# A change to a kernel

A Trainium2 kernel in raw Bass. Each change is traced through the code before it is run; then its result is given, and at the end why.

## The inputs

From the reference program:

~~~python
D_MODEL = 1024
BATCH = 1
SEQ = 512
DEPTH = 1
SSD_HEADDIM = 64
SSD_HEADS = 24
SSD_INNER = SSD_HEADS * SSD_HEADDIM
SSD_GROUPS = 4
SSD_STATE = 128
SSD_CONV = 5
SSD_CHUNK = 128
SSD_BC = 2 * SSD_GROUPS * SSD_STATE
XBC_DIM = SSD_INNER + SSD_BC
S5_GROUP = 16
S5_WIDTH = 768
S5_GROUPS = S5_WIDTH // S5_GROUP
S5_STATE = 64
N_BRANCHES = 2
IN_COLS = SSD_INNER + XBC_DIM + 2 * SSD_HEADS + S5_WIDTH + N_BRANCHES * D_MODEL
SPLITS = (SSD_INNER, SSD_INNER + XBC_DIM, SSD_INNER + XBC_DIM + 2 * SSD_HEADS,
          SSD_INNER + XBC_DIM + 2 * SSD_HEADS + S5_WIDTH)
N_EXPERTS = 16
EXPERT_FF = 2816
CAPACITY_FACTOR = 2
DEEPNORM_ALPHA = (2.0 * DEPTH) ** 0.25
DEEPNORM_BETA = (8.0 * DEPTH) ** -0.25
LN_EPS = 1e-5
RMS_EPS = 1e-5
F32 = jnp.float32
kernel_name = "hybrid_ssd_s5_ec_moe_deepnorm"
~~~

The reference program's inputs, by name, type and shape:

~~~text
x: float32 [1, 512, 1024]
w_in: float32 [1, 1024, 6960]
conv_w: float32 [1, 5, 2560]
conv_b: float32 [1, 2560]
ssd_a_log_f: float32 [1, 24]
ssd_a_log_b: float32 [1, 24]
ssd_dt_bias_f: float32 [1, 24]
ssd_dt_bias_b: float32 [1, 24]
ssd_d: float32 [1, 24]
ssd_norm_g: float32 [1, 1536]
w_out_ssd: float32 [1, 1536, 1024]
s5_a_re_f: float32 [1, 48, 64]
s5_a_im_f: float32 [1, 48, 64]
s5_log_step_f: float32 [1, 48]
s5_a_re_b: float32 [1, 48, 64]
s5_a_im_b: float32 [1, 48, 64]
s5_log_step_b: float32 [1, 48]
s5_b_re: float32 [1, 48, 64, 16]
s5_b_im: float32 [1, 48, 64, 16]
s5_c_re: float32 [1, 48, 16, 64]
s5_c_im: float32 [1, 48, 16, 64]
s5_d: float32 [1, 768]
w_glu_a: float32 [1, 768, 1024]
w_glu_b: float32 [1, 768, 1024]
w_o: float32 [1, 1024, 1024]
ln1_g: float32 [1, 1024]
ln1_b: float32 [1, 1024]
w_router: float32 [1, 1024, 16]
w_e1: float32 [1, 16, 1024, 2816]
w_e3: float32 [1, 16, 1024, 2816]
w_e2: float32 [1, 16, 2816, 1024]
ln2_g: float32 [1, 1024]
ln2_b: float32 [1, 1024]
~~~

## The kernel

This version passes the check below. Parts that the changes do not touch are left out, as marked.

~~~python
from contextlib import ExitStack
import numpy as np
import concourse.bass as bass
from concourse import mybir
F32 = mybir.dt.float32
ALU = mybir.AluOpType
ACT = mybir.ActivationFunctionType
AX = mybir.AxisListType
P = 128
D_MODEL, SEQ = 1024, 512
KT = D_MODEL // P
TT = SEQ // P
# ... lines 13 to 22 left out
NC = SEQ // T
PARAMS = 22
QB = 4
NQ = GP // QB
COL_Z, COL_XBC = 0, INNER
COL_DT = COL_XBC + XBC
COL_U = COL_DT + 2 * HEADS
COL_GA = COL_U + S5_W
# ... lines 31 to 38 stand in the diff
TWO_PI = 2 * np.pi
PI_1 = 6.28125
PI_2 = float(np.float32(np.floor((TWO_PI - PI_1) * 2 ** 22) / 2 ** 22))
PI_3 = float(np.float32(TWO_PI - PI_1 - PI_2))
ROUND = 12582912.0
PI_LIM = 3.1415925
class Space:
    def __init__(self, arena, at, end):
        self.arena, self.at, self.end = arena, at, end
    def take(self, *shape, parts=P):
        n = int(np.prod(shape))
        v = self.arena[0:parts, self.at:self.at + n]
        self.at += n
        assert self.at <= self.end, (self.at, self.end)
        if len(shape) > 1:
            names = "abcdef"[:len(shape)]
            v = v.rearrange(f"p ({' '.join(names)}) -> p {' '.join(names)}", **dict(zip(names, shape)))
        return v
class Steps:
    def __init__(self, eng, sem):
        self.eng, self.sem, self.n = eng, sem, 0
    def done(self, ins):
        ins.then_inc(self.sem, 1)
        self.n += 1
        return ins
    def wait(self):
        self.eng.wait_ge(self.sem, self.n)
# ... lines 66 to 68 left out
def last(ap, n):
    s = list(ap.shape)
    return ap.unsqueeze(len(s)).to_broadcast(s + [n])
def mid2(ap, n):
    return ap.unsqueeze(2).to_broadcast([ap.shape[0], ap.shape[1], n, ap.shape[2]])
def first(ap, n):
    return ap.unsqueeze(1).to_broadcast([ap.shape[0], n, ap.shape[1]])
def weight_slices():
    s = [("w_in", 0, KT, COL_U + P * U_SLICES[i], P * (U_SLICES[i + 1] - U_SLICES[i])) for i in range(3)]
    s += [("w_in", 0, KT, COL_DT, 2 * HEADS)]
    s += [("w_in", 0, KT, c0 + 512 * n, 512) for n in range(2) for c0 in (COL_GA, COL_GB)]
    s += [("w_in", 0, KT, COL_XBC + 512 * i, 512) for i in range(XBC // 512)]
    s += [("w_in", 0, KT, COL_Z + GI * g, GI) for g in range(GROUPS)]
    for n in range(2):
        s += [("glu_b", 0, 6, 512 * n, 512), ("glu_a", 0, 6, 512 * n, 512),
# ... lines 84 to 91 stand in the diff
    GATES = 4 * TT
    EARLY = 2
    gates_before = [EARLY] + [min(GATES, EARLY + 4 + 2 * q) for q in range(NQ)]
    FIRST_MIX = FIRST_Z + GROUPS
    NW = 2
    w_dram = {"w_in": A["w_in"][0], "w_out": A["w_out_ssd"][0], "glu_a": A["w_glu_a"][0],
              "glu_b": A["w_glu_b"][0], "w_o": A["w_o"][0]}
    u_dram = nc.dram_tensor("u_scratch", (S5_W, T, NC), F32, kind="Internal").ap()
    y_dram = nc.dram_tensor("y_scratch", (S5_W, T, NC), F32, kind="Internal").ap()
    g_dram = nc.dram_tensor("gate_scratch", (4, P, TT, 512), F32, kind="Internal").ap()
    toep_dram = nc.dram_tensor("toeplitz_scratch", (S5_W, (2 * T - 1) * S5_K), F32, kind="Internal").ap()
    with ExitStack() as ctx:
        WORDS = 53200
        arena = ctx.enter_context(nc.sbuf_tensor("arena", [P, WORDS], F32))
        ps = ctx.enter_context(nc.psum_tensor("ps", [P, 8, 512], F32))
        def sem(name):
            return ctx.enter_context(nc.semaphore(name))
        C = Space(arena, 0, 2300)
        ident, m_le, m_gt, m_ge, m_lt, ones = (C.take(P) for _ in range(6))
        chunk_no = C.take(NC)
        slot_no = C.take(CAP)
# ... lines 113 to 117 left out
        da, w_end, e_cs, e_all = (C.take(TT, 2 * HEADS) for _ in range(4))
        C0 = C.at
        W0 = WORDS - NW * KT * 512
        wring = Space(arena, W0, WORDS).take(NW, KT, 512)
        R = Space(arena, C0, W0)
        xT = R.take(KT, SEQ)
        ysT = R.take(S5_W // P, SEQ)
        yT_at = R.at
        uT = ysT
        S = Space(arena, R.at, W0)
        x_nat = S.take(TT, D_MODEL)
# ... lines 129 to 141 left out
        toep = S.take(QB, 2 * T - 1, S5_K, parts=2 * S5_K)
        eye2, d_diag, d_col = S.take(S5_K, parts=32), S.take(GP, S5_K, parts=32), S.take(GP, parts=32)
# ... lines 144 to 147 left out
        zr, zi, t1, t2, sr, si = (S.take(QB, NC) for _ in range(6))
        E = Space(arena, S.at, W0)
        b_raw, c_nat = E.take(2, GP, S5_K), E.take(GP // 8, 2, P)
        par_raw = E.take(6, P, parts=GP)
        ls_raw = E.take(2, 2, parts=GP)
        vec_a, vec_b, vec_d = E.take(P, parts=120), E.take(P, parts=INNER // P), E.take(2 * S5_K, parts=GP)
# ... lines 154 to 159 left out
        S = Space(arena, yT_at, W0)
        yT = S.take(INNER // P, SEQ)
        mix_at = S.at
        xs = S.take(TT, INNER)
        bn = S.take(TT, GROUPS * P)
        bT, cT = S.take(GROUPS, SEQ), S.take(GROUPS, SEQ)
        zg_odd, zg_even = S.take(TT, GI), S.take(TT, GI)
        zg = (zg_even, zg_odd)
        ty5 = Space(arena, S.at - TT * GI, W0).take(S5_W // P, SEQ)
# ... lines 169 to 172 left out
        S2 = Space(arena, S.at, W0)
        xraw = S2.take(4, SEQ + CONV - 1)
        cacc = S2.take(4, SEQ)
        xc = S2.take(4, SEQ)
        S = Space(arena, S.at, W0)
        dmat, uf, emat, gmat = S.take(HG, P), S.take(HG, P), S.take(HG, P), S.take(2, HG, P)
        S = Space(arena, S2.at - 4 * SEQ, W0)
        rhs_f, rhs_b = S.take(HG, P), S.take(HG, P)
        S = Space(arena, mix_at, W0)
# ... lines 182 to 184 left out
        RING = 12 * 2048
        S = Space(arena, max(S.at, C0 + RING), W0)
        mix = S.take(TT, D_MODEL)
        mixT = S.take(2, KT, P)
        mix_end = S.at
        x_res = S.take(TT, D_MODEL)
        h = S.take(TT, D_MODEL)
        lnrow = S.take(2, D_MODEL)
        stats, mv = S.take(2, 6), S.take(TT, 4)
        w_r = S.take(KT, EXPERTS)
        hT = S.take(KT, P)
# ... lines 196 to 213 stand in the diff
        sin_done v_ready w_ready rot_angle rot_sin rot_ready gate_ps gate_copied g_stored sg_loaded bd_ready
        toep_ps toep_built toep_stored toep_loaded wT_ps wT_copied F_ps F_read par_ready conv_tap sel_built
        tab_ready X_ready y5_ps y5_copied y5_stored yT5_loaded ysT_ready slice_used dve_step act_step
        pool_step m_cleared maps_cleared xbc_ps xbc_raw conv_done silu_done nat_ps nat_copied z_ps z_silu
        xw_ready st_ps carried cb_ps segm_ps segm_exp mats_ready g_ready yd_ps y_read gate_ready rms_sqrt
# ... lines 219 to 233 stand in the diff
            for c in range(TT):
                sp.dma_start(x_nat[:, c], A["x"][0][P * c:P * c + P]).then_inc(x_loaded[c], 16)
            def released(i):
                if i < FIRST_GATE:
                    return (s.u_ps, U_SLICES[i + 1]) if i < 3 else (s.dt_ps, 1)
                if i < FIRST_XBC:
                    return s.gate_ps, TT * (i - FIRST_GATE + 1)
# ... lines 241 to 244 left out
                half, j = divmod(i - FIRST_MIX, 4)
# ... lines 246 to 248 left out
            def slices(i0, i1):
                for i in range(i0, i1):
                    name, k0, nk, c0, w = SL[i]
                    if i >= NW:
                        sp.wait_ge(*released(i - NW))
                    src = w_rows[name].rearrange("(k p) n -> p k n", p=P)[:, k0:k0 + nk, c0:c0 + w]
                    sp.dma_start(wring[:, i % NW, 0:nk, 0:w], src).then_inc(slice_loaded[i % NW], 16)
            def toeplitz_blocks(q):
                sp.wait_ge(s.toep_built, q + 1)
                sp.dma_start(toep_dram.rearrange("(g j) w -> j g w", j=2 * S5_K)[:, QB * q:QB * q + QB, :],
                             toep.rearrange("p g i k -> p g (i k)")).then_inc(s.toep_stored, 16)
                sp.wait_ge(s.toep_stored, 16 * (q + 1))
                for b in range(2):
                    for t in range(T):
                        r0 = b * T * S5_K + t * S5_K
                        src = toep_dram.rearrange("(g b j) w -> b j g w", b=2, j=S5_K)[
                            b, :, QB * q:QB * q + QB, (T - 1 - t) * S5_K:(2 * T - 1 - t) * S5_K]
                        sp.dma_start(M[r0:r0 + S5_K, QB * q:QB * q + QB, b * T * S5_K:(b + 1) * T * S5_K], src).then_inc(s.toep_loaded, 16)
            def y_to_dram(q):
                sp.wait_ge(s.y5_copied, q + 1)
                for b in range(2):
                    for t in range(T):
                        r0 = b * T * S5_K + t * S5_K
                        dst = y_dram.rearrange("(g b k) t c -> b t k g c", b=2, k=S5_K)[b, t, :, QB * q:QB * q + QB, :]
                        sp.dma_start(dst, y5[r0:r0 + S5_K].rearrange("p (g c) -> p g c", g=QB)).then_inc(s.y5_stored, 16)
            slices(0, FIRST_GATE + 1)
            sp.wait_ge(s.u_stored, 16 * (S5_W // P))
            for b in range(2):
                for t in range(T):
                    r0 = b * T * S5_K + t * S5_K
                    sp.dma_start(U[r0:r0 + S5_K], u_dram.rearrange("(g b j) s c -> b s j g c", b=2, j=S5_K)[b, t]).then_inc(s.u_loaded, 16)
            slices(FIRST_GATE + 1, FIRST_GATE + 2)
            sp.wait_ge(s.m_cleared, 1)
# ... lines 282 to 291 left out
            sp.wait_ge(s.gate_ready, (GROUPS - 1) * TT)
            sp.wait_ge(s.y5_stored, 16 * 2 * T * NQ)
            sp.dma_start(ty5, y_dram.rearrange("(n p) t c -> p n (t c)", p=P)).then_inc(s.yT5_loaded, 16)
            slices(FIRST_MIX + 1, FIRST_MIX + 2)
            sp.wait_ge(s.yt_copied, 3 * GROUPS * TT)
            sp.wait_ge(s.g_stored, 16 * GATES)
            for half in range(2):
                for j in range(2):
                    sp.dma_start(sg[:, half, j], g_dram[2 * half + j]).then_inc(s.sg_loaded, 16)
            slices(FIRST_MIX + 2, len(SL))
            sp.wait_ge(s.mix_ps, 1)
            sp.dma_start(x_res, A["x"][0].rearrange("(t p) d -> p t d", p=P)).then_inc(s.xres_loaded, 16)
            for i, name in enumerate(("ln1_g", "ln1_b")):
# ... lines 305 to 325 stand in the diff
            sp.wait_ge(s.out_stored, 16 * TT)
        def state_maps(eng, n, tmp, q):
            if q >= 1:
                eng.wait_ge(s.bd_ready, q)
            gs = slice(QB * q, QB * q + QB)
            tmp = [x.rearrange("p (g i k) -> p g i k", g=QB, k=S5_K) for x in tmp]
            for d in range(2):
                powers = pt[:, 1, :, 0, gs, 1:] if d == 0 else pt[:, 0, :, 1, gs, 0:T]
                b_re, b_im = (mid2(bbar[:, d, r, gs, :], T) for r in range(2))
                p_re, p_im = (last(powers[:, r], S5_K) for r in range(2))
                o = [wc[:, :, d, r, :].rearrange("p g (i k) -> p g i k", k=S5_K) for r in range(2)]
                for t, (x, y) in enumerate(((p_re, b_re), (p_im, b_im), (p_re, b_im), (p_im, b_re))):
# ... lines 338 to 340 left out
                ins = eng.tensor_tensor(o[1], tmp[2], tmp[3], ALU.add)
# ... lines 342 to 348 left out
        def _(pool):
# ... lines 350 to 352 left out
            for m, step, op in ((ident, 1, ALU.is_equal), (m_le, 1, ALU.is_ge), (m_gt, -1, ALU.is_gt), (m_ge, -1, ALU.is_ge), (m_lt, 1, ALU.is_gt)):
# ... lines 354 to 357 left out
            pool.iota(slot_no, pattern=[[1, CAP]], base=1, channel_multiplier=0,
# ... lines 359 to 362 left out
            pool.wait_ge(s.xT_ps, KT)
            pool.memset(vbd, 0.0).then_inc(s.maps_cleared, 1)
            def tables(q, d):
# ... lines 366 to 371 left out
                for k in range(LEVELS):
                    m = 2 ** k
                    re, im = (last(rot[:, r, k, d, gs], m) for r in range(2))
                    tmp = [pool_tmp[:, i, 0:QB * m].rearrange("p (g c) -> p g c", g=QB) for i in range(4)]
                    for t, (x, y) in enumerate(((c, re), (sn, im), (c, im), (sn, re))):
# ... lines 377 to 379 left out
                    ins = pool.tensor_tensor(sn[:, :, m:2 * m], tmp[2], tmp[3], ALU.add)
# ... lines 381 to 391 left out
            for i in range(GROUPS * TT):
# ... lines 393 to 398 left out
                pool.tensor_tensor(rhs_b, first(m_ge, HG), last(da[:, c, b], P), ALU.mult).then_inc(s.mats_ready, 1)
# ... lines 400 to 405 left out
                pool.tensor_tensor(dmat, dmat, uf, ALU.add).then_inc(s.mats_ready, 1)
        @block.scalar
        def _(act):
            n = Steps(act, s.act_step)
            def f(out, in_, func, **kw):
                return act.activation(out, in_, func, **kw)
# ... lines 412 to 438 left out
            for c in range(S5_W // P):
                act.wait_ge(s.u_ps, c + 1)
                f(uT[:, c, :].rearrange("p (s c) -> p c s", s=T), ps[:, c % 2, :].rearrange("p (c s) -> p c s", s=T),
                  ACT.Copy).then_inc(s.u_copied, 1)
# ... lines 443 to 496 left out
            for q in range(NQ):
                for j in range(QB):
# ... lines 499 to 502 left out
                    f(wT[:, i % 2].rearrange("p a b -> p (a b)"), ps[:, 5 + i % 2, :], ACT.Copy).then_inc(s.wT_copied, 1)
# ... lines 504 to 510 left out
            for b in range(XBC // 512 + 1):
                for j in range(4):
                    i = 4 * b + j
                    if i < 20:
# ... lines 515 to 517 left out
                        f(xraw[:, j, 2:2 + SEQ], ps[:, i % 2, :], ACT.Copy).then_inc(s.xbc_raw, 1)
                for j in range(4):
                    i = 4 * (b - 1) + j
                    if 0 <= i < 16:
                        act.wait_ge(s.nat_ps, i + 1)
                        src = ps[:, 2 + i % 2, :].rearrange("p (c w) -> p c w", c=TT)
                        dst = xs[:, :, P * i:P * i + P] if i < 12 else bn[:, :, P * (i - 12):P * (i - 11)]
                        f(dst, src, ACT.Copy).then_inc(s.nat_copied, 1)
                for j in range(4):
                    i = 4 * b + j
                    if i < 20:
# ... lines 529 to 534 left out
                        dst = xc[:, j, :] if i < 12 else (bT[:, i - 12, :] if i < 16 else cT[:, i - 16, :])
                        f(dst, cacc[:, j, :], ACT.Silu).then_inc(s.silu_done, 1)
            def z_gate(g, c):
# ... lines 538 to 540 left out
                f(zg[g % 2][:, c, :], ps[:, int(g * TT + c == 1), 0:GI], ACT.Silu).then_inc(s.z_silu, 1)
# ... lines 542 to 556 left out
            for i in range(GROUPS * TT):
                g, c = divmod(i, TT)
# ... lines 559 to 564 left out
                if i + Z_AHEAD < GROUPS * TT:
                    z_gate(*divmod(i + Z_AHEAD, TT))
                elif c == TT - 2:
                    act.wait_ge(s.yT5_loaded, 16)
                    for k in range(S5_W // P):
                        f(ysT[:, k, :].rearrange("p (c s) -> p c s", s=T), ty5[:, k, :].rearrange("p (s c) -> p c s", s=T),
                          ACT.Copy).then_inc(s.ysT_ready, 1)
# ... lines 572 to 580 left out
            def mix_transposed(c):
                for j in range(2):
                    act.wait_ge(s.mixT_ps, 2 * c + j + 1)
                    if c >= 2:
                        act.wait_ge(s.wo_ps, 2 * (c - 1))
                    f(mixT[:, c % 2, 4 * j:4 * j + 4, :].rearrange("p a b -> p (a b)"), ps[:, 2 * j, :], ACT.Copy).then_inc(s.mixT_copied, 1)
# ... lines 587 to 589 left out
            def h_transposed(c):
                for j in range(2):
# ... lines 592 to 594 left out
                    f(hT[:, 4 * j:4 * j + 4, :].rearrange("p a b -> p (a b)"), ps[:, 1, :], ACT.Copy).then_inc(s.hT_copied, 1)
                f(acc[:, c, :], h[:, c, :], ACT.Copy, scale=ALPHA).then_inc(s.acc_init, 1)
# ... lines 597 to 603 left out
            act.wait_ge(s.h_ready, TT)
            for i, name in enumerate(("ln2_g", "ln2_b")):
                act.dma_start(lnrow[:, i, :], A[name][0].partition_broadcast(P)).then_inc(s.ln_loaded, 16)
            act.wait_ge(s.max_ready, 1)
            for c in range(TT):
                r = f(ex_t[:, c, :], logit[:, c, :], ACT.Exp, bias=sm[:, 1, c:c + 1], accum_out=sm[:, 2, c:c + 1])
            r.then_inc(s.rexp_done, 1)
            act.wait_ge(s.affT_ps, 1)
# ... lines 612 to 633 stand in the diff
        def _(pe):
            def mm(out, lhsT, rhs, a, z):
                return pe.matmul(out, lhsT, rhs, start=a, stop=z)
            used = [0]
            def slice_wait():
                i = used[0]
                pe.wait_ge(slice_loaded[i % NW], 16 * (i // NW + 1))
# ... lines 641 to 648 left out
            for i in range(2 * TT):
                c, j = divmod(i, 2)
# ... lines 651 to 653 left out
                for k in range(4):
                    r = pe.transpose(ps[:, i % 2, P * k:P * k + P], x_nat[:, c, P * (4 * j + k):P * (4 * j + k + 1)], ident)
                r.then_inc(s.xT_ps, 1)
            def parameters_transposed():
                pe.wait_ge(s.params_loaded, 16 * PARAMS)
                pe.wait_ge(s.ls_filled, 1)
                for r in range(2):
                    for q in range(GP // 8):
                        pe.transpose(ps[:, 2 + r, P * q:P * q + P], c_nat[:, q, r, :], ident)
                for i in range(6):
                    pe.transpose(ps[:, 4, GP * i:GP * i + GP], par_raw[:, i, :], ident[0:GP, 0:GP])
                pe.transpose(ps[:, 4, 144:264], vec_a, ident[0:120, 0:120])
                pe.transpose(ps[:, 4, 264:276], vec_b, ident[0:12, 0:12])
                pe.transpose(ps[0:2 * S5_K, 4, 276:300], vec_d, ident[0:GP, 0:GP]).then_inc(s.vec_ps, 1)
            pe.wait_ge(s.xT_copied, KT)
            for i in range(S5_W // P):
# ... lines 670 to 675 left out
                for k in range(KT):
                    r = mm(ps[:, i % 2, :], w[:, k, P * (i - i0):P * (i - i0) + P], xT[:, k, :], k == 0, k == KT - 1)
                r.then_inc(s.u_ps, 1)
            w = slice_wait()
            for c in range(TT):
                for k in range(KT):
                    r = mm(ps[:, 5, 48 * c:48 * c + 48], xT[:, k, P * c:P * c + P], w[:, k, 0:48], k == 0, k == KT - 1)
            r.then_inc(s.dt_ps, 1)
            gate_w = [None]
            def gate(t, bank):
# ... lines 686 to 688 left out
                for k in range(KT):
                    r = mm(ps[:, bank, :], xT[:, k, P * c:P * c + P], gate_w[0][:, k, :], k == 0, k == KT - 1)
# ... lines 691 to 698 left out
            mm(ps[:, 6, 0:8 * H].rearrange("p (c h) -> p c h", c=TT), ones, da, True, True).then_inc(s.seg_ps, 1)
            def toeplitz(q):
# ... lines 701 to 704 left out
                for d in range(2):
                    i0 = 0 if d == 0 else S5_K
                    for g in range(QB):
                        at = (d * QB + g) * 64
# ... lines 709 to 759 left out
            for b in range(XBC // 512 + 1):
# ... lines 761 to 771 left out
                for j in range(4):
                    i = 4 * (b - 1) + j
                    if 0 <= i < 16:
# ... lines 775 to 777 left out
                        src = xc[:, j, :] if i < 12 else bT[:, i - 12, :]
# ... lines 779 to 788 left out
            def added_states(g, j):
                for d, c in ((0, j), (1, TT - 1 - j)):
# ... lines 791 to 794 left out
                    mm(ps[:, 6 + d, 0:GI], bn[:, c, P * g:P * g + P], xw[:, d, :], True, True).then_inc(s.st_ps, 1)
            def scores_and_segments(i):
# ... lines 797 to 800 left out
                mm(ps[:, 4, 0:P], bT[:, g, q], cT[:, g, q], True, True).then_inc(s.cb_ps, 1)
# ... lines 802 to 859 left out
            for m in range(6):
# ... lines 861 to 870 left out
                for half in range(halves):
                    w = slice_wait()
                    for c in range(TT):
                        if half == 0 and m >= 2:
                            pe.wait_ge(*before(m - 2, c))
                        for kk in range(nk):
                            r = mm(ps[:, m_bank[m % 2][c], :], lhs[:, nk * half + kk, P * c:P * c + P], w[:, kk, :],
                                   half == 0 and kk == 0, half == halves - 1 and kk == nk - 1)
                        if half == halves - 1:
                            r.then_inc(s.mix_ps, 1)
                        elif c == TT - 1:
                            r.then_inc(s.slice_used, 1)
            w_o = []
            def mix_transposed(c):
                pe.wait_ge(s.mix_ready, TT + c + 1)
# ... lines 886 to 889 left out
                for j in range(2):
                    for k in range(4):
                        kk = 4 * j + k
                        r = pe.transpose(ps[:, 2 * j, P * k:P * k + P], mix[:, c, P * kk:P * kk + P], ident)
                    r.then_inc(s.mixT_ps, 1)
            def out_product(c):
# ... lines 896 to 900 left out
                for j in range(2):
                    if c == 0:
                        w_o.append(slice_wait())
                    for k in range(KT):
                        r = mm(ps[:, o_bank[c % 2][j], :], mixT[:, c % 2, k, :], w_o[j][:, k, :], k == 0, k == KT - 1)
                    r.then_inc(s.wo_ps, 1)
            def router(c):
                pe.wait_ge(s.h_ready, c + 1)
                for j in range(2):
                    if 2 * c + j >= 1:
                        pe.wait_ge(s.hT_copied, 2 * c + j)
                    for k in range(4):
                        kk = 4 * j + k
                        r = pe.transpose(ps[:, 1, P * k:P * k + P], h[:, c, P * kk:P * kk + P], ident)
# ... lines 915 to 917 left out
                for k in range(KT):
                    r = mm(ps[:, 5, EXPERTS * c:EXPERTS * c + EXPERTS], hT[:, k, :], w_r[:, k, :], k == 0, k == KT - 1)
                r.then_inc(s.logit_ps, 1)
            for c in range(TT + 3):
                if 3 <= c:
                    router(c - 3)
                if c < TT:
# ... lines 925 to 934 stand in the diff
            r.then_inc(s.affT_ps, 1)
            pe.wait_ge(s.slotT_ready, 1)
# ... lines 937 to 1009 stand in the diff
            tt, ts, stt = dve.tensor_tensor, dve.tensor_scalar, dve.scalar_tensor_tensor
            def reduce_phase(out, x, k, tmp, ready=None):
                n.link(ts(k, x, 1.0 / TWO_PI, ROUND, ALU.mult, ALU.add))
                n.link(ts(k, k, -ROUND, None, ALU.add))
                n.link(stt(tmp, k, -PI_1, x, ALU.mult, ALU.add))
                n.link(stt(out, k, -PI_2, tmp, ALU.mult, ALU.add))
                n.link(stt(tmp, k, -PI_3, out, ALU.mult, ALU.add))
# ... lines 1017 to 1022 left out
            def cmul(o_re, o_im, a_re, a_im, b_re, b_im, t):
# ... lines 1024 to 1028 left out
                n.link(tt(o_im, t[2], t[3], ALU.add))
            def maps(q):
# ... lines 1031 to 1037 left out
                for d in range(2):
# ... lines 1039 to 1041 left out
                    p_re, p_im = (last(powers[:, r], S5_K) for r in range(2))
                    for t, (x, y) in enumerate(((p_re, c_re), (p_im, c_im), (p_re, c_im), (p_im, c_re))):
# ... lines 1044 to 1054 left out
            for i in range(2 * TT):
                c, j = divmod(i, 2)
# ... lines 1057 to 1060 left out
            for d in range(2):
                r = dve.tensor_copy(par_raw[:, 3 * d + 2, :].rearrange("g (b p) -> g b p", b=2), last(ls_raw[:, d, :], S5_P))
# ... lines 1063 to 1140 left out
            ts(rot_flat[0], rot_flat[0], 1.0, None, ALU.add).then_inc(s.rot_ready, 1)
# ... lines 1142 to 1149 left out
            def toeplitz_rows(q):
# ... lines 1151 to 1158 left out
                tt(o[:, :, T - 1, :], o[:, :, T - 1, :], k[:, 0, :, 0, :], ALU.add).then_inc(s.toep_built, 1)
# ... lines 1160 to 1233 left out
            def carry(g, j):
                for d, c in ((0, j), (1, TT - 1 - j)):
# ... lines 1236 to 1238 left out
                    if j:
# ... lines 1240 to 1243 left out
                        tt(to, to, ps[:, 6 + d, 0:GI], ALU.add).then_inc(s.carried, 1)
# ... lines 1245 to 1261 left out
            for i in range(GROUPS * TT):
# ... lines 1263 to 1280 left out
                tt(y0, y0, ps[:, 5, 0:GI], ALU.add).then_inc(s.y_read, 1)
# ... lines 1282 to 1295 left out
            for hf in range(2):
# ... lines 1297 to 1304 left out
                for c in range(TT):
                    o = mix[:, c, cs]
                    dve.wait_ge(s.mix_ps, TT * (3 * hf + 2) + c + 1)
                    if hf or c:
                        dve.wait_ge(s.mix_ready, TT * hf + c)
# ... lines 1310 to 1312 left out
                    tt(o, o, tmix, ALU.add).then_inc(s.mix_ready, 1)
# ... lines 1314 to 1320 left out
            def normed(out, c):
                return stt(out, out, mv[:, c, 3:4], lnrow[:, 1, :], ALU.mult, ALU.add)
            dve.wait_ge(s.xres_loaded, 16)
            dve.wait_ge(s.ln_loaded, 32)
            for c in range(TT):
                for j in range(2):
                    dve.wait_ge(s.wo_ps, 2 * c + j + 1)
                    r = stt(x_res[:, c, 512 * j:512 * j + 512], x_res[:, c, 512 * j:512 * j + 512], ALPHA,
                            ps[:, o_bank[c % 2][j], :], ALU.mult, ALU.add)
# ... lines 1330 to 1338 left out
            lg = ps[:, 5, 0:TT * EXPERTS].rearrange("p (c e) -> p c e", c=TT)
            n.done(dve.tensor_copy(logit, lg))
            n.link(dve.tensor_reduce(sm[:, 0, :], lg, AX.X, ALU.max))
            ts(sm[:, 1, :], sm[:, 0, :], -1.0, None, ALU.mult).then_inc(s.max_ready, 1)
            dve.wait_ge(s.rexp_done, 1)
            n.link(dve.reciprocal(sm[:, 3, :], sm[:, 2, :]))
            tt(aff, ex_t, last(sm[:, 3, :], EXPERTS), ALU.mult).then_inc(s.aff_ready, 1)
            dve.wait_ge(s.affT_copied, 1)
            for r in range(CAP // 8):
                src = affT if r == 0 else work
                n.link(dve.max(top8[:, r, :], src))
                n.link(dve.match_replace(work, top8[:, r, :], src, -1.0))
            n.link(tt(affT, affT, work, ALU.not_equal))
            n.link(dve.tensor_tensor_scan(work, affT, affT, 0.0, ALU.add, ALU.bypass))
# ... lines 1353 to 1378 stand in the diff
                    dve.wait_ge(s.ln2_var, c)
                moments(acc[:, c, :], c, s.ln2_var)
            dve.wait_ge(s.ln2_var, TT)
            for c in range(TT):
                centred(acc[:, c, :], acc[:, c, :], c)
                if c == 0:
                    dve.wait_ge(s.ln2_std, 1)
                    n.link(dve.reciprocal(mv[:, :, 3:4], mv[:, :, 2:3]))
                normed(acc[:, c, :], c).then_inc(s.ln2_ready, 1)
# ... lines 1388 to 1391 left out
def kernel(**inputs):
# ... lines 1393 to 1396 left out
    aps = {n: nc.dram_tensor(f"in_{n}", arrays[f"in_{n}"].shape, F32, kind="ExternalInput").ap() for n in NAMES}
    out = nc.dram_tensor("out", (1, SEQ, D_MODEL), F32, kind="ExternalOutput").ap()
    encoder(nc, aps, out)
    return run_bass_kernel_spmd(nc, [arrays], core_ids=[0]).results[0]["out"]
~~~

## The check

Each version is built for the chip and then run in the instruction-level simulator with its race detector on. The run must end, and the outputs must be finite and agree with the reference within bounds. A version can fail by a data race, a semaphore race, a deadlock, NaN or inf, wrong values, a read of memory that it has not written, or a refusal by the build. The simulator fills memory that was never written with NaN and refuses most reads of bytes that still belong to an earlier tile.

## Change 1, to the kernel above

~~~diff
--- before.py
+++ after.py
@@ -31,8 +31,9 @@
 COL_GB = COL_GA + D_MODEL
 EXPERTS, FF = 16, 2816
 CAP = 2 * SEQ // EXPERTS
-FC = 256
-NCH = FF // FC
+CHUNKS = ((0, 1024), (1024, 1024), (2048, 768))
+PAIRS = EXPERTS // 2
+SLOTS, SLOT = 16, 2048
 U_SLICES = (0, 1, 4, 6)
 ALPHA = 2.0 ** 0.25
 EPS = 1e-5
@@ -84,8 +85,22 @@
               ("w_out", 0, 6, 512 * n, 512), ("w_out", 6, 6, 512 * n, 512)]
     s += [("w_o", 0, KT, 0, 512), ("w_o", 0, KT, 512, 512)]
     return s
+def expert_groups():
+    g = []
+    for p in range(PAIRS):
+        for ch in range(3):
+            g += [("up", p, ch, k) for k in range(KT // 2)]
+            q, c = (p, ch - 1) if ch else (p - 1, 2)
+            if q >= 0:
+                g += [("down", q, c, j) for j in range(CHUNKS[c][1] // 256)]
+    return g + [("down", PAIRS - 1, 2, j) for j in range(CHUNKS[2][1] // 256)]
 def encoder(nc, A, out):
     SL = weight_slices()
+    GROUPS_E = expert_groups()
+    first_unit, unit_group = {}, []
+    for g in GROUPS_E:
+        first_unit[g] = len(unit_group)
+        unit_group += [g] * (4 if g[0] == "up" else 2)
     FIRST_GATE = 4
     FIRST_XBC = FIRST_GATE + 4
     FIRST_Z = FIRST_XBC + XBC // 512
@@ -196,18 +211,19 @@
         m_bank = ((0, 2, 3, 4), (1, 5, 6, 7))
         o_bank = ((3, 4), (6, 7))
         acc = x_res
-        S3 = Space(arena, W0, WORDS)
-        logit, ex_t = S3.take(TT, EXPERTS), S3.take(TT, EXPERTS)
-        sm = S3.take(4, TT)
-        affT, work, cum = (S3.take(SEQ, parts=EXPERTS) for _ in range(3))
-        top8 = S3.take(CAP // 8, 8, parts=EXPERTS)
-        ring = arena[:, C0:C0 + RING].rearrange("p (k n w) -> p k n w", k=6, n=2)
+        slots = [arena[:, C0 + SLOT * i:C0 + SLOT * (i + 1)] for i in range(RING // SLOT)]
+        slots += [arena[:, W0 + SLOT * i:W0 + SLOT * (i + 1)] for i in range(SLOTS - RING // SLOT)]
         S = Space(arena, C0 + RING, mix_end)
+        logit, ex_t = S.take(TT, EXPERTS), S.take(TT, EXPERTS)
+        sm = S.take(4, TT)
+        top8 = S.take(CAP // 8, 8, parts=EXPERTS)
         aff, slotv = S.take(TT, EXPERTS), S.take(TT, EXPERTS)
         sel, selg = S.take(TT, 2, CAP), S.take(TT, 2, CAP)
         selgT = S.take(TT, P)
         xin = S.take(KT, P)
-        s_h1, hid, hidT = S.take(2, 256), S.take(2, 256), S.take(2, 2, P)
+        S3 = Space(arena, S.at, mix_end)
+        affT, work, cum = (S3.take(SEQ, parts=EXPERTS) for _ in range(3))
+        hid, hidT = S.take(1024), S.take(KT, P)
         ye = S.take(D_MODEL)
         names = """b_loaded params_loaded broadcasts_loaded consts_ready xT_ps xT_copied vec_ps u_ps u_copied u_stored u_loaded
         dt_ps dt_abs dt_exp dt_ln da_ready seg_ps seg_exp ls_filled step_exp lr_ready tanh_done theta_ready
@@ -219,15 +235,24 @@
         yn_ready yt_ps yt_copied mix_ps mix_sig mix_read glu_done mix_ready mixT_ps mixT_copied wo_ps wo_read
         var_ready std_ready h_ready xres_loaded ln_loaded hT_ps hT_copied wr_loaded logit_ps max_ready
         rexp_done aff_ready affT_ps affT_copied slotT_ready slot_ps slots_ready sel_ready xin_ps xin_copied
-        selT_ps selT_copied silu_pair hid_ready hidT_ps hidT_copied ye_copied sc_ps acc_added acc_init ln2_var
+        selT_ps selT_copied up_ps silu_half hid_ready hidT_ps hidT_copied y_ps ye_copied sc_ps acc_added acc_init group_used ln2_var
         ln2_std ln2_ready out_stored""".split()
         sems = {n: sem(n) for n in names}
         x_loaded = [sem(f"x_loaded_{i}") for i in range(TT)]
         slice_loaded = [sem(f"slice_loaded_{i}") for i in range(NW)]
-        w_loaded = [[sem(f"expert_{k}_{i}_loaded") for i in range(2)] for k in range(6)]
-        w_used = [sem(f"expert_{k}_used") for k in range(6)]
+        slot_loaded = [sem(f"slot_loaded_{i}") for i in range(SLOTS)]
         s = type("Sems", (), sems)
         w_rows = {n: w_dram[n] for n in w_dram}
+        group_released, n_used = {}, 0
+        for g in GROUPS_E:
+            kind, p, ch, j = g
+            if kind == "up" and j == KT // 2 - 1:
+                group_released[g] = (s.up_ps, 4 * (3 * p + ch + 1))
+            elif kind == "down" and ch == 2 and j == CHUNKS[2][1] // 256 - 1:
+                group_released[g] = (s.y_ps, 2 * (p + 1))
+            else:
+                n_used += 1
+                group_released[g] = (s.group_used, n_used)
         block = ctx.enter_context(nc.Block())
         @block.sync
         def _(sp):
@@ -305,21 +330,22 @@
                 sp.dma_start(lnrow[:, i, :], A[name][0].partition_broadcast(P)).then_inc(s.ln_loaded, 16)
             sp.dma_start(w_r, A["w_router"][0].rearrange("(k p) e -> p k e", p=P)).then_inc(s.wr_loaded, 16)
             w_e = [A["w_e1"][0], A["w_e3"][0], A["w_e2"][0]]
-            with sp.Fori(0, EXPERTS // 4) as it:
-                for u in range(2):
-                    for c in range(NCH):
-                        i = NCH * u + c
-                        for kind in range(6):
-                            which, e = divmod(kind, 2)
-                            w = w_e[which][bass.ds(4 * it + 2 * u + e, 1)].rearrange("a m n -> (a m) n")
-                            if which < 2:
-                                src = w.rearrange("(k p) f -> p k f", p=P)[:, :, FC * c:FC * c + FC]
-                                dst = ring[:, kind, i % 2].rearrange("p (k f) -> p k f", k=KT)
-                            else:
-                                src = w[FC * c:FC * c + FC].rearrange("(j p) d -> p j d", p=P)
-                                dst = ring[:, kind, i % 2].rearrange("p (j d) -> p j d", j=2)
-                            sp.wait_ge(w_used[kind], 2 * NCH * it + i + 1)
-                            sp.dma_start(dst, src).then_inc(w_loaded[kind][i % 2], 16)
+            sp.wait_ge(s.mix_ready, 2 * TT)
+            for u, g in enumerate(unit_group):
+                kind, p, ch, j = g
+                which, e = divmod(u - first_unit[g], 2)
+                f0, w = CHUNKS[ch]
+                if kind == "up":
+                    src = w_e[which][2 * p + e].rearrange("(k p) f -> p k f", p=P)[:, 2 * j:2 * j + 2, f0:f0 + w]
+                else:
+                    src = w_e[2][2 * p + e].rearrange("(k p) d -> p k d", p=P)[:, f0 // P + 2 * j:f0 // P + 2 * j + 2, :]
+                    w = D_MODEL
+                if u == RING // SLOT:
+                    sp.wait_ge(s.wo_ps, 2 * TT)
+                if u >= SLOTS:
+                    sp.wait_ge(*group_released[unit_group[u - SLOTS]])
+                dst = slots[u % SLOTS][:, 0:2 * w].rearrange("p (k f) -> p k f", k=2)
+                sp.dma_start(dst, src).then_inc(slot_loaded[u % SLOTS], 16)
             for c in range(TT):
                 sp.wait_ge(s.ln2_ready, c + 1)
                 sp.dma_start(out[0][P * c:P * c + P], acc[:, c, :]).then_inc(s.out_stored, 16)
@@ -612,22 +638,43 @@
             f(affT, ps[0:EXPERTS, 3, :], ACT.Copy).then_inc(s.affT_copied, 1)
             act.wait_ge(s.slot_ps, 1)
             f(slotv, ps[:, 4, 0:TT * EXPERTS].rearrange("p (c e) -> p c e", c=TT), ACT.Copy).then_inc(s.slots_ready, 1)
-            with act.Fori(0, EXPERTS // 4) as it:
-                for u in range(2):
-                    for j in range(2):
-                        act.wait_ge(s.xin_ps, 4 * it + 2 * u + j + 1)
-                        f(xin[:, 4 * j:4 * j + 4, :].rearrange("p a b -> p (a b)"), ps[:, 5 + j, :], ACT.Copy).then_inc(s.xin_copied, 1)
-                    act.wait_ge(s.selT_ps, 2 * it + u + 1)
-                    f(selgT.rearrange("p a b -> p (a b)"), ps[:, 7, :], ACT.Copy).then_inc(s.selT_copied, 1)
-                    for c in range(NCH):
-                        i = NCH * u + c
-                        act.wait_ge(w_used[3], 2 * NCH * it + i + 3)
-                        f(s_h1[:, i % 2, :], ps[:, i % 2, 0:256], ACT.Silu).then_inc(s.silu_pair, 1)
-                        act.wait_ge(s.hidT_ps, 2 * NCH * it + i + 1)
-                        f(hidT[:, i % 2].rearrange("p a b -> p (a b)"), ps[:, 2, 256 * (i % 2):256 * (i % 2) + 256], ACT.Copy).then_inc(s.hidT_copied, 1)
-                    act.wait_ge(w_used[5], 2 * NCH * it + NCH * (u + 1) + 2)
-                    for j in range(2):
-                        f(ye[:, 512 * j:512 * j + 512], ps[:, 3 + j, :], ACT.Copy).then_inc(s.ye_copied, 1)
+            def token_columns(p):
+                for j in range(2):
+                    act.wait_ge(s.xin_ps, 2 * p + j + 1)
+                    f(xin[:, 4 * j:4 * j + 4, :].rearrange("p a b -> p (a b)"), ps[:, 6 + j, :], ACT.Copy).then_inc(s.xin_copied, 1)
+            def gated(p, ch):
+                i, w = 3 * p + ch, CHUNKS[ch][1] // 2
+                for n_ in range(2):
+                    act.wait_ge(s.up_ps, 4 * i + n_ + 1)
+                    act.wait_ge(s.hidT_ps, 2 * i)
+                    f(hid[:, w * n_:w * n_ + w], ps[:, n_, 0:w], ACT.Silu).then_inc(s.silu_half, 1)
+            def hidden_columns(p, ch):
+                i, tiles = 3 * p + ch, CHUNKS[ch][1] // P
+                for j in range(2):
+                    act.wait_ge(s.hidT_ps, 2 * i + j + 1)
+                    nt = min(4, tiles - 4 * j)
+                    f(hidT[:, 4 * j:4 * j + nt, :].rearrange("p a b -> p (a b)"), ps[:, 6 + j, 0:P * nt], ACT.Copy).then_inc(s.hidT_copied, 1)
+            def expert_rows(p):
+                for j in range(2):
+                    act.wait_ge(s.y_ps, 2 * p + j + 1)
+                    if p >= 1:
+                        act.wait_ge(s.sc_ps, 2 * TT * p)
+                    f(ye[:, 512 * j:512 * j + 512], ps[:, 4 + j, :], ACT.Copy).then_inc(s.ye_copied, 1)
+            token_columns(0)
+            for p in range(PAIRS):
+                gated(p, 0)
+                if p:
+                    expert_rows(p - 1)
+                hidden_columns(p, 0)
+                gated(p, 1)
+                hidden_columns(p, 1)
+                act.wait_ge(s.selT_ps, p + 1)
+                f(selgT.rearrange("p a b -> p (a b)"), ps[:, 6, :], ACT.Copy).then_inc(s.selT_copied, 1)
+                gated(p, 2)
+                if p + 1 < PAIRS:
+                    token_columns(p + 1)
+                hidden_columns(p, 2)
+            expert_rows(PAIRS - 1)
             act.wait_ge(s.ln2_var, TT)
             f(mv[:, :, 2:3], mv[:, :, 1:2], ACT.Sqrt, bias=eps_col).then_inc(s.ln2_std, 1)
         @block.tensor
@@ -925,10 +972,6 @@
                     mix_transposed(c)
                 if 1 <= c <= TT:
                     out_product(c - 1)
-                if c == 1:
-                    pe.wait_ge(s.mix_ready, 2 * TT)
-                    for k in range(6):
-                        pe.nop().then_inc(w_used[k], 2)
             pe.wait_ge(s.aff_ready, 1)
             for c in range(TT):
                 r = pe.transpose(ps[0:EXPERTS, 3, P * c:P * c + P], aff[:, c, :], ident)
@@ -937,73 +980,110 @@
             for c in range(TT):
                 r = pe.transpose(ps[:, 4, EXPERTS * c:EXPERTS * c + EXPERTS], cum[:, P * c:P * c + P], ident[0:EXPERTS, 0:EXPERTS])
             r.then_inc(s.slot_ps, 1)
-            with pe.Fori(0, EXPERTS // 4) as it:
-                for u in range(2):
-                    pair = 2 * it + u
-                    pe.wait_ge(s.sel_built, pair + 1)
-                    for j in range(2):
-                        for k in range(4):
-                            for c in range(TT):
-                                kk = 4 * j + k
-                                r = mm(ps[:, 5 + j, P * k:P * k + P], h[:, c, P * kk:P * kk + P],
-                                       sel[:, c].rearrange("p a b -> p (a b)"), c == 0, c == TT - 1)
-                        r.then_inc(s.xin_ps, 1)
-                    def hidden(i, which):
-                        for e in range(2):
-                            pe.wait_ge(w_loaded[2 * which + e][i % 2], 16 * NCH * it + 16 * (i // 2 + 1))
-                        for k in range(KT):
-                            if i == NCH * u and which == 0 and k % 4 == 0:
-                                pe.wait_ge(s.xin_copied, 2 * pair + 1 + k // 4)
+            def weights(g, which, e, w):
+                u = first_unit[g] + 2 * which + e
+                pe.wait_ge(slot_loaded[u % SLOTS], 16 * (u // SLOTS + 1))
+                return slots[u % SLOTS][:, 0:2 * w].rearrange("p (k f) -> p k f", k=2)
+            def gather(p):
+                pe.wait_ge(s.sel_built, p + 1)
+                pe.wait_ge(s.hidT_copied, 6 * p)
+                if p >= 1:
+                    pe.wait_ge(s.selT_copied, p)
+                for j in range(2):
+                    for k in range(4):
+                        for c in range(TT):
+                            kk = 4 * j + k
+                            r = mm(ps[:, 6 + j, P * k:P * k + P], h[:, c, P * kk:P * kk + P],
+                                   sel[:, c].rearrange("p a b -> p (a b)"), c == 0, c == TT - 1)
+                    r.then_inc(s.xin_ps, 1)
+            def up(p, ch):
+                i, w = 3 * p + ch, CHUNKS[ch][1]
+                hw = w // 2
+                if ch == 0:
+                    pe.wait_ge(s.xin_copied, 2 * p + 2)
+                pe.wait_ge(s.hid_ready, 2 * i)
+                for k2 in range(KT // 2):
+                    g = ("up", p, ch, k2)
+                    for which in range(2):
+                        wt = [weights(g, which, e, w) for e in range(2)]
+                        for kk in range(2):
+                            k = 2 * k2 + kk
+                            for n_ in range(2):
+                                for e in range(2):
+                                    r = mm(ps[64 * e:64 * e + 64, 2 * which + n_, 0:hw], xin[:, k, 64 * e:64 * e + 64],
+                                           wt[e][:, kk, hw * n_:hw * n_ + hw], k == 0, k == KT - 1)
+                                if k == KT - 1:
+                                    r.then_inc(s.up_ps, 1)
+                    if k2 < KT // 2 - 1:
+                        r.then_inc(s.group_used, 1)
+            def turn(p, ch):
+                i, tiles = 3 * p + ch, CHUNKS[ch][1] // P
+                pe.wait_ge(s.hid_ready, 2 * i + 2)
+                if ch < 2:
+                    pe.wait_ge(s.hidT_copied, 2 * i)
+                    pe.wait_ge(s.acc_added, 2 * TT * (p if ch else max(p - 1, 0)))
+                    pe.wait_ge(s.xin_copied, 2 * p + 2)
+                elif p + 1 < PAIRS:
+                    pe.wait_ge(s.xin_copied, 2 * p + 4)
+                else:
+                    pe.wait_ge(s.selT_copied, p + 1)
+                for j in range(2):
+                    for k in range(min(4, tiles - 4 * j)):
+                        t = 4 * j + k
+                        r = pe.transpose(ps[:, 6 + j, P * k:P * k + P], hid[:, P * t:P * t + P], ident)
+                    r.then_inc(s.hidT_ps, 1)
+            def down(p, ch):
+                i, pairs = 3 * p + ch, CHUNKS[ch][1] // 256
+                pe.wait_ge(s.hidT_copied, 2 * i + 2)
+                if ch == 0 and p >= 1:
+                    pe.wait_ge(s.ye_copied, 2 * p)
+                for j in range(pairs):
+                    g = ("down", p, ch, j)
+                    wt = [weights(g, 0, e, D_MODEL) for e in range(2)]
+                    final = ch == 2 and j == pairs - 1
+                    for t in range(2):
+                        for n_ in range(2):
                             for e in range(2):
-                                w = ring[:, 2 * which + e, i % 2].rearrange("p (k f) -> p k f", k=KT)
-                                r = mm(ps[64 * e:64 * e + 64, i % 2, FC * which:FC * which + FC],
-                                       xin[:, k, 64 * e:64 * e + 64], w[:, k, :], k == 0, k == KT - 1)
-                                if k == KT - 1:
-                                    r.then_inc(w_used[2 * which + e], 1)
-                        return r
-                    def turn(i):
-                        pe.wait_ge(s.hid_ready, 2 * NCH * it + i + 1)
-                        for j in range(2):
-                            r = pe.transpose(ps[:, 2, 256 * (i % 2) + P * j:256 * (i % 2) + P * j + P], hid[:, i % 2, P * j:P * j + P], ident)
-                        r.then_inc(s.hidT_ps, 1)
-                    def down(i, c):
-                        pe.wait_ge(s.hidT_copied, 2 * NCH * it + i + 1)
-                        for e in range(2):
-                            pe.wait_ge(w_loaded[4 + e][i % 2], 16 * NCH * it + 16 * (i // 2 + 1))
-                        for j in range(2):
-                            for n in range(2):
-                                for e in range(2):
-                                    w = ring[:, 4 + e, i % 2].rearrange("p (j d) -> p j d", j=2)
-                                    r = mm(ps[64 * e:64 * e + 64, 3 + n, :], hidT[:, i % 2, j, 64 * e:64 * e + 64],
-                                           w[:, j, 512 * n:512 * n + 512], c == 0 and j == 0, c == NCH - 1 and j == 1)
-                                    if j == 1 and n == 1:
-                                        r.then_inc(w_used[4 + e], 1)
-                    for c in range(NCH):
-                        i = NCH * u + c
-                        if i >= 2:
-                            pe.wait_ge(s.hid_ready, 2 * NCH * it + i - 1)
-                        hidden(i, 0)
-                        if c >= 1:
-                            turn(i - 1)
-                        else:
-                            pe.wait_ge(s.sel_ready, pair + 1)
-                            for k in range(TT):
-                                r = pe.transpose(ps[:, 7, P * k:P * k + P], selg[:, k].rearrange("p a b -> p (a b)"), ident)
-                            r.then_inc(s.selT_ps, 1)
-                        hidden(i, 1)
-                        if c >= 1:
-                            down(i - 1, c - 1)
-                    turn(NCH * u + NCH - 1)
-                    down(NCH * u + NCH - 1, NCH - 1)
-                    pe.wait_ge(s.selT_copied, pair + 1)
-                    for k in range(2 * TT):
-                        c, j = divmod(k, 2)
-                        if k < 2:
-                            pe.wait_ge(s.ye_copied, 2 * pair + k + 1)
-                        else:
-                            pe.wait_ge(s.acc_added, 2 * TT * pair + k - 1)
-                        mm(ps[:, 5 + k % 2, :], selgT[:, c, :], ye[:, 512 * j:512 * j + 512], True, True).then_inc(s.sc_ps, 1)
-                    pe.wait_ge(s.acc_added, 2 * TT * pair + 2 * TT)
+                                r = mm(ps[64 * e:64 * e + 64, 4 + n_, :], hidT[:, 2 * j + t, 64 * e:64 * e + 64],
+                                       wt[e][:, t, 512 * n_:512 * n_ + 512], ch == 0 and j == 0 and t == 0, final and t == 1)
+                            if final and t == 1:
+                                r.then_inc(s.y_ps, 1)
+                    if not final:
+                        r.then_inc(s.group_used, 1)
+            def scatter(p):
+                for k in range(2 * TT):
+                    c, j = divmod(k, 2)
+                    if k < 2:
+                        pe.wait_ge(s.ye_copied, 2 * p + k + 1)
+                        pe.wait_ge(s.hidT_copied, 2 * min(3 * (p + 1) + 1, 3 * PAIRS))
+                    else:
+                        pe.wait_ge(s.acc_added, 2 * TT * p + k - 1)
+                    mm(ps[:, 6 + k % 2, :], selgT[:, c, :], ye[:, 512 * j:512 * j + 512], True, True).then_inc(s.sc_ps, 1)
+            def gates_transposed(p):
+                pe.wait_ge(s.sel_ready, p + 1)
+                pe.wait_ge(s.hidT_copied, 6 * p + 4)
+                for k in range(TT):
+                    r = pe.transpose(ps[:, 6, P * k:P * k + P], selg[:, k].rearrange("p a b -> p (a b)"), ident)
+                r.then_inc(s.selT_ps, 1)
+            gather(0)
+            for p in range(PAIRS):
+                up(p, 0)
+                if p:
+                    down(p - 1, 2)
+                turn(p, 0)
+                up(p, 1)
+                if p:
+                    scatter(p - 1)
+                down(p, 0)
+                turn(p, 1)
+                gates_transposed(p)
+                up(p, 2)
+                if p + 1 < PAIRS:
+                    gather(p + 1)
+                down(p, 1)
+                turn(p, 2)
+            down(PAIRS - 1, 2)
+            scatter(PAIRS - 1)
         @block.vector
         def _(dve):
             n = Steps(dve, s.dve_step)
@@ -1353,26 +1433,38 @@
             tt(cum, work, affT, ALU.mult).then_inc(s.slotT_ready, 1)
             dve.wait_ge(s.slots_ready, 1)
             dve.wait_ge(s.acc_init, TT)
-            with dve.Fori(0, EXPERTS // 4) as it:
-                for u in range(2):
-                    pair = 2 * it + u
-                    e0 = bass.ds(4 * it + 2 * u, 2)
-                    numbers = slot_no.unsqueeze(1).unsqueeze(1).to_broadcast([P, TT, 2, CAP])
-                    tt(sel, numbers, last(slotv[:, :, e0], CAP), ALU.is_equal).then_inc(s.sel_built, 1)
-                    dve.wait_ge(s.sel_built, pair + 1)
-                    tt(selg, sel, last(aff[:, :, e0], CAP), ALU.mult).then_inc(s.sel_ready, 1)
-                    for c in range(NCH):
-                        i = NCH * u + c
-                        dve.wait_ge(s.silu_pair, 2 * NCH * it + i + 1)
-                        if i >= 2:
-                            dve.wait_ge(s.hidT_ps, 2 * NCH * it + i - 1)
-                        tt(hid[:, i % 2, :], s_h1[:, i % 2, :], ps[:, i % 2, 256:512], ALU.mult).then_inc(s.hid_ready, 1)
-                    for k in range(2 * TT):
-                        c, j = divmod(k, 2)
-                        o = acc[:, c, 512 * j:512 * j + 512]
-                        dve.wait_ge(s.sc_ps, 2 * TT * pair + k + 1)
-                        tt(o, o, ps[:, 5 + k % 2, :], ALU.add).then_inc(s.acc_added, 1)
-                    dve.wait_ge(s.acc_added, 2 * TT * pair + 2 * TT)
+            def selection(p):
+                numbers = slot_no.unsqueeze(1).unsqueeze(1).to_broadcast([P, TT, 2, CAP])
+                if p >= 1:
+                    dve.wait_ge(s.xin_ps, 2 * p)
+                    dve.wait_ge(s.selT_ps, p)
+                tt(sel, numbers, last(slotv[:, :, 2 * p:2 * p + 2], CAP), ALU.is_equal).then_inc(s.sel_built, 1)
+                dve.wait_ge(s.sel_built, p + 1)
+                tt(selg, sel, last(aff[:, :, 2 * p:2 * p + 2], CAP), ALU.mult).then_inc(s.sel_ready, 1)
+            def hidden(p, ch):
+                i, w = 3 * p + ch, CHUNKS[ch][1] // 2
+                for n_ in range(2):
+                    dve.wait_ge(s.silu_half, 2 * i + n_ + 1)
+                    dve.wait_ge(s.up_ps, 4 * i + n_ + 3)
+                    o = hid[:, w * n_:w * n_ + w]
+                    tt(o, o, ps[:, 2 + n_, 0:w], ALU.mult).then_inc(s.hid_ready, 1)
+            def accumulate(p):
+                for k in range(2 * TT):
+                    c, j = divmod(k, 2)
+                    o = acc[:, c, 512 * j:512 * j + 512]
+                    dve.wait_ge(s.sc_ps, 2 * TT * p + k + 1)
+                    tt(o, o, ps[:, 6 + k % 2, :], ALU.add).then_inc(s.acc_added, 1)
+            selection(0)
+            for p in range(PAIRS):
+                hidden(p, 0)
+                hidden(p, 1)
+                if p:
+                    accumulate(p - 1)
+                if p + 1 < PAIRS:
+                    selection(p + 1)
+                hidden(p, 2)
+            accumulate(PAIRS - 1)
+            dve.wait_ge(s.acc_added, 2 * TT * PAIRS)
             dve.wait_ge(s.ln_loaded, 64)
             for c in range(TT):
                 if c:
~~~

### Trace

1. The diff, in order.
   - Constants: `FC`/`NCH` become `CHUNKS` (1024, 1024, 768), `PAIRS` = 8, 16 slots of 2048 words.
   - `expert_groups()` lists weight groups; `unit_group` and `first_unit` give 4 load units per "up" group and 2 per "down".
   - Memory: `ring` becomes `slots`. `logit`, `ex_t`, `sm`, `top8` move out of the `W0` region, and `affT`, `work`, `cum` alias `hid`/`hidT`. `s_h1` goes.
   - Semaphores: `up_ps`, `silu_half`, `y_ps`, `group_used`, `slot_loaded` are new; `w_loaded`, `w_used`, `silu_pair` go; `group_released` is built.
   - SP: the weight loop is unrolled over slots, with waits on `mix_ready` and `wo_ps`.
   - ACT: `token_columns`, `gated`, `hidden_columns`, `expert_rows`.
   - PE: the `w_used` nops go; `gather`, `up`, `turn`, `down`, `scatter`, `gates_transposed` use banks 0-3, 4-5 and 6-7.
   - DVE: `selection`, `hidden`, `accumulate`.

2. Space. `RING // SLOT` is 12, and the 8192 words at `W0` give 4 more slots, 16 in all. From `C0 + RING` the takes are 64+64+16+64+64+64+512+512+512+1024 = 2896 words, then `hid`, `hidT` and `ye` at 1024 each: 5968. The region holds at least `mix` plus `mixT`, 4096+2048 = 6144, so it fits. `S3` needs 1536 from offset 2896 and fits as well.

3. Does `cum`, `affT` or `work` get overwritten too early? The first writer of `hid` is `gated(0, 0)`, after `up_ps` 1. PE increments that after its transposes of `cum`, and matmuls finish in program order. The DVE scans end before `slotT_ready`, which PE waited on. Closed.

4. Are the first slots free at `sp.wait_ge(s.mix_ready, 2 * TT)`? The eighth `mix_ready` follows `dve.wait_ge(s.mix_ps, TT * (3 * hf + 2) + c + 1)` = 24, so all six mix products have read `yT` and `ysT`. Slots 12-15 cover `wring`; `sp.wait_ge(s.wo_ps, 2 * TT)` stands before unit 12, after the last read of `w_o`. Closed.

5. Weight order. `expert_groups` gives up(p,0), down(p-1,2), up(p,1), down(p,0), up(p,2), down(p,1), and at the end down(7,2). PE calls them in that order, so `group_used` rises in the order `n_used` was counted. For p=0, ch=0 the units are 0-15, k2=0 using units 0-3. Unit 16 (up(0,1), k2=0) refills slot 0 after `group_used` 1. The last "up" group of a chunk carries `up_ps` 4(3p+ch+1), reached by its four increments. Source slices agree: `f0 // P + 2 * j` ends at 16+4+2 = 22 = FF/128. Closed.

6. Banks 0-3. In `up`, `up_ps` 4i+1 and 4i+2 mean banks 0 and 1 are done; 4i+3 and 4i+4 mean banks 2 and 3. ACT waits 4i+n_+1 for bank n_, and DVE 4i+n_+3 for bank 2+n_. The next `up` waits `hid_ready` 2i, after both reads. The two experts write partitions 0-63 and 64-127, which are different quadrants; the Trainium skill's PSUM page says clearing by the first matmul is per bank and quadrant, so neither expert clears the other's sum. Closed.

7. Banks 6 and 7 are shared by `gather`, `turn`, `gates_transposed` and `scatter`, so their waits need running by hand. In `hidden_columns`, each of two trips does `.then_inc(s.hidT_copied, 1)`, also for the 768 chunk (4 tiles, then 2). That is 2 per chunk: 2 after chunk (0,0), 4 after (0,1), 6 after (0,2). No other line shown increments it; `h_transposed` uses `hT_copied`.

8. PE at p=0. `gather(0)` waits `hidT_copied` 0 and passes. `up(0,0)` needs `xin_copied` 2, given by `token_columns(0)`. `turn(0,0)` waits `hid_ready` 2, `acc_added` 0 and `xin_copied` 2: met. `up(0,1)`, then `down(0,0)` waits `hidT_copied` 2: met. `turn(0,1)` waits `hid_ready` 4 and `hidT_copied` 2: met. `gates_transposed(0)` waits `hidT_copied` 6*0+4 = 4: met by `hidden_columns(0, 1)`. `up(0,2)` waits `hid_ready` 4 and runs. Next comes `gather(1)`.

9. What does `gather(1)` need? Its lines are `pe.wait_ge(s.sel_built, p + 1)` = 2, `pe.wait_ge(s.hidT_copied, 6 * p)` = 6, and `selT_copied` 1. DVE reaches `selection(1)` after `hidden(0, 1)`; its waits `xin_ps` 2 and `selT_ps` 1 are met, so `sel_built` 2 arrives. `selT_copied` 1 also arrives, from ACT after `hidden_columns(0, 1)`. `hidT_copied` stands at 4 and needs two more.

10. Can the two more come? They are issued by `hidden_columns(0, 2)` (i=2), which waits `hidT_ps` 5 and 6. `hidT_ps` is at 4 after `turn(0,1)`; 5 and 6 come from `turn(0, 2)`. On PE the order is `up(p, 2)`, `gather(p + 1)`, `down(p, 1)`, `turn(p, 2)`, so `turn(0, 2)` stands behind the blocked wait. Besides, ACT issues `token_columns(p + 1)` before `hidden_columns(p, 2)`, and that waits `xin_ps` 3, which only `gather(1)` gives. Both routes close the cycle. The wait belonging to this position, by the count of `gates_transposed`, is 6p+4 in terms of the pair just computed; here it is 6p+6.

11. Could another engine release it? DVE runs `hidden(0, 2)` to `hid_ready` 6, then `accumulate(0)` at p=1 follows `hidden(1, 0)`, which waits on `silu_half` 7 from ACT. SP keeps loading until a slot's group is unreleased, then waits on PE. Nothing increments `hidT_copied`.

12. Remaining places up to the stop. `xin` is rewritten only after `xin_ps` 3, behind `up(0,2)`. `hid` at chunk 1 is rewritten after `hidT_ps` 2. `hidT` is rewritten by `hidden_columns(0, 1)` after `hidT_ps` 3, issued behind `down(0, 0)`, so its reads are done. `hid` at chunk 2 waits `hidT_ps` 4. Banks 4 and 5 in `down(0,0)` follow the ACT read of `slotv` through `slots_ready` and `sel_built`, and the DVE read of the logits. No race precedes the stop.

13. Forecast: the stop at `gather(1)` depends on no timing and falls in the first pair on every schedule, so a hang is expected: PE waiting for `hidT_copied` 6, ACT for `xin_ps` 3. Nothing found earlier in the build or run would be met first.

Verdict before the run: it deadlocks (chance of passing: 3 in 100).

### Result

The version deadlocked.

~~~text
DeadlockException: Deadlock detected!
simulate(): machine quiescent with 9 timeline(s) still parked — deadlock:
  Core 0: PE waits for ACT, ACT waits for PE.
  Core 0: PE is stuck at I-5831 (EventSemaphore, just before kernel.py:683): hidT_copied (Sem216) is 4 and must be >= 6. ACT I-3054 (Activation, kernel.py:437) would add 1, but comes 2 instructions after I-3050, where ACT is stuck; 43 more instructions would add to it.
  Core 0: ACT is stuck at I-3050 (Activation, kernel.py:437): xin_ps (Sem208) is 2 and must be >= 3. PE I-5847 (Matmult, kernel.py:683) would add 1, but comes 16 instructions after I-5831, where PE is stuck; 13 more instructions would add to it.
  Core 0: SP is stuck at I-383 (DMACopy, kernel.py:348): group_used (Sem222) is 13 and must be >= 14. PE I-5874 (Matmult, kernel.py:683) would add 1, but comes 41 instructions after I-5831, where PE is stuck; 138 more instructions would add to it.
  Core 0: PL is stuck at I-11219 (EventSemaphore, just after kernel.py:432): barrier_Pool_Activation_PE_DVE_SP_gather (Sem96) is 0 and must be >= 4. ACT I-11210 (Drain, just after kernel.py:437) would add 1, but comes 182 instructions after I-3050, where ACT is stuck; 3 more instructions would add to it.
  Core 0: DVE is stuck at I-10885 (EventSemaphore, just before kernel.py:1450
~~~

## Trying a fix

Steps 9 and 10 found it: PE's wait for `hidT_copied` 6, standing at 4, is `gather(1)`; ACT's `xin_ps` 3 is `token_columns(1)`. Called one pair ahead, `gather` needs 6p-2. Other waits on banks 6 and 7, recounted, do not share the slip.

~~~diff
--- before.py
+++ after.py
@@ -987,5 +987,5 @@
             def gather(p):
                 pe.wait_ge(s.sel_built, p + 1)
-                pe.wait_ge(s.hidT_copied, 6 * p)
+                pe.wait_ge(s.hidT_copied, max(6 * p - 2, 0))
                 if p >= 1:
                     pe.wait_ge(s.selT_copied, p)
~~~

`gather(1)` now waits for 4, which `hidden_columns(0, 1)` supplies; `selT_copied` still guards bank 6 after the gate transposes. `turn(0, 2)` then waits for `xin_copied` 4, so both banks stay ordered. Followed to pair 7, the counts end at `hidT_copied` 48 and `acc_added` 64 with no further cycle. The remaining risk is a race or wrong value that the early stop hid, perhaps through left-out lines. Chance of passing: 88 in 100.

The patched version passed the check.

The run confirms that the lower count frees the cycle and that no race, wrong value or second stop follows in the simulator; the patched version was not run on a chip. The patch cures the fault: 4, and later 10, 16 and so on, is what the reuse of banks 6 and 7 needs. `max` keeps the first call's wait at 0. It gives up nothing: `gather(p + 1)` still stands ahead of `down(p, 1)`.

## Why change 1 failed

The rule is in the code: waits taken in order on two engines that form a cycle. Before the change, the transposes of `hid` had bank 2, the gather banks 5 and 6 and the gates bank 7. A gather therefore needed no count of `hidT_copied`, and the wait for `acc_added` at the end of each pair covered the banks shared with the scatter. A chip would hang too (not run); the Trainium skill's page on hangs names unsatisfiable semaphore waits as a cause.

The trace in hindsight. The forecast was right, and steps 7 to 10 decide it. Step 11's view of SP is confirmed as well: 3+3+4+3 = 13 `group_used` increments precede the stop. Step 4's remark that all readers of `yT` and `ysT` are covered leans partly on left-out lines; the patched version ran to the end without a complaint there.

To carry over. When a loop is software-pipelined and a buffer shared by several uses is guarded by a running count, check each wait's value from both sides. It must cover the last use that has to end before the buffer is written again, and it must be reachable without any increment that depends on work that the waiting engine issues after the wait, whether directly or through the order of the producing engine.
